# A change to a kernel

A Trainium2 kernel in raw Bass. Each change is traced through the code before it is run; then its result is given, and at the end why.

## The inputs

From the reference program:

~~~python
D_MODEL = 1024
BATCH = 1
SEQ = 256
DEPTH = 2
CHUNK = 64
N_META = 16
EPS = 1e-6
GLA_HEADS = 4
GLA_DV = D_MODEL // 2 // GLA_HEADS
GLA_DK = GLA_DV // 2
GLA_LOWRANK = 16
GLA_TAU = 16.0
FOX_DH = 64
FOX_HEADS = D_MODEL // 2 // FOX_DH
Q_BLOCK = 128
FORGET_BIAS_INIT = 4.0
D_FF = 128 * (-(-8 * D_MODEL // (3 * 128)))
CONV_W = 3
GLA_WIDTH = GLA_HEADS * GLA_DV
FOX_WIDTH = FOX_HEADS * FOX_DH
MIX_WIDTH = GLA_WIDTH + FOX_WIDTH
IN_SIZES = (GLA_HEADS * GLA_DK, GLA_HEADS * GLA_DK, GLA_WIDTH, GLA_WIDTH, GLA_LOWRANK,
            FOX_WIDTH, FOX_WIDTH, FOX_WIDTH, FOX_HEADS)
N_IN = sum(IN_SIZES)
DEPTH_2 = 1
ATTN_HEADS = 8
ATTN_KV_HEADS = 2
ATTN_HEAD_DIM = 64
Q_PER_KV = ATTN_HEADS // ATTN_KV_HEADS
WINDOW = 128
ATTN_BLOCK = WINDOW
ATTN_WIDTH = ATTN_HEADS * ATTN_HEAD_DIM
KV_WIDTH = ATTN_KV_HEADS * ATTN_HEAD_DIM
HGRN_HEADS = 4
HGRN_KEY_DIM = 128
HGRN_VAL_DIM = 128
HGRN_WIDTH = HGRN_HEADS * HGRN_VAL_DIM
HGRN_KEY_WIDTH = HGRN_HEADS * HGRN_KEY_DIM
def setup_inputs(seed=0):
    out = dict(first_inputs(seed))
    for name, value in second_inputs(seed + 1).items():
        if name != "x":
            out[name + "_2"] = value
    return out
def setup_inputs(seed=0):
    import zlib
    import numpy as np
    out = dict(_drawn_inputs(seed))
    spreads = {}
    factors = {'gla_norm': 2.797,
     'ln1_pre_2': 4.45,
     'ln1_post_2': 8.0,
     'ln2_post_2': 36.013,
     'attn_sinks_2': 21.648,
     'attn_out_norm_2': 5.398,
     'hgrn_lb_2': 8.0,
     'hgrn_out_norm_2': 8.0,
     'b_router_group_2': 3.673,
     'b_router_expert_2': 6.757}
    for name, (base, spread) in spreads.items():
        noise = np.random.default_rng([zlib.crc32(name.encode()), seed]).standard_normal(out[name].shape)
        drawn = base * np.exp(spread * noise) if base else spread * noise
        out[name] = __import__('jax').numpy.asarray(drawn.astype(out[name].dtype))
    for name, factor in factors.items():
        out[name] = (out[name] * factor).astype(out[name].dtype)
    return out
~~~

## The kernel

This version passes the check below. Parts that the changes do not touch are left out, as marked.

~~~python
from contextlib import ExitStack
import concourse.bass as bass
from concourse import mybir
F32 = mybir.dt.float32
F32R = mybir.dt.float32r
BF16 = mybir.dt.bfloat16
I32 = mybir.dt.int32
U32 = mybir.dt.uint32
ALU = mybir.AluOpType
ACT = mybir.ActivationFunctionType
AX_X = mybir.AxisListType.X
P = 128
DEPTH = 2
META = 16
T = 272
T2 = 256
D = 1024
KT = D // P
EPS = 1e-6
DFF = 2816
# ... lines 21 to 26 stand in the diff
HG_C = 32
NEXP = 32
OVER = 3
NBLK = NEXP + OVER
# ... lines 31 to 33 left out
SCORE_AT = [0, META, 2 * META + P]
HG_BANK = [5, 7]
HEADS = [0, 4, 1, 5, 2, 6, 3, 7]
CW = 256
# ... lines 38 to 41 left out
IN_AT = {"gq": 0, "gk": 256, "gv": 512, "gr": 1024, "glr": 1536, "fq": 1552, "fk": 2064, "fv": 2576, "ff": 3088}
IN_ORDER = [("fk", 0), ("fq", 0), ("fv", 0), ("fk", 1), ("fq", 1), ("fv", 1),
            ("gk", 0), ("gv", 0), ("gv", 1), ("gr", 0), ("gr", 1), ("gq", 0)]
# ... lines 45 to 47 left out
UP_FROM = [0] * (DEPTH - 1) + [META - 2]
DOWN_FROM = [0] * (DEPTH - 1) + [META]
# ... lines 50 to 52 left out
    at = 0
# ... lines 54 to 62 left out
def gemm_groups():
    out = []
    for l in range(DEPTH):
        out += [("in", l, i) for i in range(len(IN_ORDER))]
# ... lines 67 to 73 left out
def bank_pairs():
    pair, prev, last = {}, {}, {}
# ... lines 76 to 78 left out
        pair[kind, l, i], prev[kind, l, i] = b, last.get(b)
        last[b] = (kind, l, i)
# ... lines 81 to 100 left out
        self.sem, self.order, self.known = sem, order, known
# ... lines 102 to 104 left out
    def event(self, *key):
        self.order.append(self.flat(key))
        return 1
    def after(self, *key):
        return 1 if self.known is None else self.known[self.flat(key)] + 1
def build(nc, A, out, spread, known):
    orders = {}
    with ExitStack() as ctx:
        def sem(name):
            return ctx.enter_context(nc.semaphore(name))
        def signal(name):
            orders[name] = []
            numbers = None if known is None else {k: n for n, k in enumerate(known[name])}
            return Signal(sem("s_" + name), orders[name], numbers)
        top = [-(-nc.sbuf_base // 64) * 64]
        def sb(name, shape, dt=F32, at=None):
            n = 2 if dt == BF16 else 4
            for s in shape[1:]:
                n *= s
            if at is None:
                off, top[0] = top[0], top[0] + -(-n // 32) * 32
            else:
                off, at[0] = at[0], at[0] + -(-n // 32) * 32
                assert at[0] <= at[1], name
            return nc.alloc_sbuf_tensor_at(name, list(shape), dt, offset=off)
# ... lines 130 to 150 left out
        ident, ones_1 = sb("ident", [P, P]), sb("ones_1", [P, P])
        ones_d, ones_v, ones_a, ones_f = (sb(n, [P, P]) for n in ("ones_d", "ones_v", "ones_a", "ones_f"))
        after = sb("after", [P, P])
# ... lines 154 to 159 left out
        sel = sb("sel", [72, FOX_H], F32R)
# ... lines 161 to 183 left out
        late_end = top[0]
        glr1 = sb("glr1", [17, T])
        negc = sb("negc", [72, T], F32R)
# ... lines 187 to 196 stand in the diff
        Pq = sb("Pq", [P, 2, 3, T], at=m)
        m = [pq_at + 4 * 6 * T, late_end]
        part_sum = sb("part_sum", [P, 2, T], at=m)
# ... lines 200 to 209 left out
        m = [ada_at, ada_at + 2 * 8 * CW * 4]
# ... lines 211 to 252 left out
        ps = [ctx.enter_context(nc.psum_tensor(f"ps{i}", [P, 512], F32)) for i in range(8)]
        SUM = ps[7][:, 64:64 + T]
# ... lines 255 to 273 left out
        s_logged = signal("logged")
# ... lines 275 to 295 left out
        s_turned = signal("turned")
        s_pv = signal("pv")
# ... lines 298 to 314 left out
        s_gla_e = signal("gla_e")
# ... lines 316 to 330 left out
        s_drained_act = signal("drained_act")
# ... lines 332 to 346 left out
        s_rec2 = signal("rec2")
        s_routed = signal("routed")
        s_r = signal("r")
# ... lines 350 to 359 stand in the diff
        s_va = signal("va")
        s_a_copied = signal("a_copied")
        s_pt2 = signal("pt2")
        s_prob2 = signal("prob2")
        s_drained_dve = signal("drained_dve")
# ... lines 365 to 398 left out
        def pair(g):
            return PAIR[g]
        ACT_DRAINS = {"gv", "gr", "fv", "fq", "fh", "qh", "gh", "ka", "qa", "ih"}
        def drained(eng, g):
            kind, l, i = g
            if kind in ("out", "down"):
                eng.wait_ge(s_xt.sem, s_xt.after("o" if kind == "out" else "d", l, 2 * i + 1))
            elif kind == "up":
                eng.wait_ge(s_convolved.sem, s_convolved.after(l, i))
            elif kind == "out2":
                eng.wait_ge(s_mixout.sem, s_mixout.after(2 * i + 1))
            else:
                name = (IN_ORDER if kind == "in" else IN2_ORDER)[i][0]
                if name in ACT_DRAINS or name == "gq":
                    eng.wait_ge(s_drained_act.sem, s_drained_act.after(g))
                if name not in ACT_DRAINS:
                    eng.wait_ge(s_drained_dve.sem, s_drained_dve.after(g))
# ... lines 416 to 434 left out
        def pieces(n):
# ... lines 436 to 458 left out
            if kind == "out2":
                cs = slice(CW * i, CW * (i + 1))
# ... lines 461 to 546 left out
        def stat_average(pe, key, i):
# ... lines 548 to 553 left out
            elif i == first and no:
# ... lines 555 to 557 left out
                else:
                    pe.wait_ge(s_logged.sem, s_logged.after(STATS[other][0]))
# ... lines 560 to 567 left out
        def stat_root(act, key):
# ... lines 569 to 574 left out
            act.activation(r, sum_bank(key)[:, 0:w], ACT.Ln, bias=epst[:, 0:1]).then_inc(s_logged.sem, s_logged.event(key))
            act.wait_ge(s_logged.sem, s_logged.after(key))
# ... lines 577 to 611 left out
        def gemm(pe, g, xkey, w, tokens=False, c0=0, order=range(8), between=None):
            if PREV[g]:
                drained(pe, PREV[g])
            b = pair(g)
            js = range(3 if g[0] == "down" else 1)
            k = 0
            for j in js:
                n = CHUNK_NO[(g, j)]
                pe.wait_ge(s_w_lo.sem, s_w_lo.after(CHUNKS[n]))
                h, lo = whi[SLOT[n]], wlo[SLOT[n]]
                nk = k_tiles(n)
                k0 = DOWN_K[j][0] if g[0] == "down" else 0
                fresh = xkey is not None and g[2] == 0
                if g[0] == "down" and g[2] == 0:
                    pe.wait_ge(s_h_lo.sem, s_h_lo.after(g[1], k0 + nk - 1))
                xa, xb = (hhi, hlo) if g[0] == "down" else (xhi, xlo)
                if tokens:
                    tiles = [(ps[b + 1][:, 0:CW], 0), (ps[b][:, 0:CW], META), (ps[b][:, CW:2 * CW], META + P)] \
                        if w == T else [(ps[b][:, 0:CW], 0), (ps[b][:, CW:2 * CW], P)]
                    for no_, (dst, t0) in enumerate(tiles):
                        for k in range(8):
                            if fresh and no_ == 0:
                                pe.wait_ge(s_x_lo.sem, s_x_lo.after(xkey, k))
                            a = slice(t0, t0 + P)
                            mm = product(pe, dst, xa[:, k, a], xb[:, k, a], h[:, k, :], lo[:, k, :], k == 0, k == 7)
                            n_ = len(tiles)
                            if between is not None and (8 * no_ + k) % n_ == n_ - 1:
                                between((8 * no_ + k) // n_)
                else:
                    for at, k in enumerate(order[:nk]):
                        if fresh:
                            pe.wait_ge(s_x_lo.sem, s_x_lo.after(xkey, k))
                        for mt in range(2):
                            c = slice(mt * P, mt * P + P)
                            mm = product(pe, ps[b + mt][:, c0:w], h[:, k, c], lo[:, k, c], xa[:, k0 + k, c0:w],
                                         xb[:, k0 + k, c0:w], at == 0 and j == js[0], at == nk - 1 and j == js[-1])
                        if between is not None:
                            between(k)
                mm.then_inc(s_w_used.sem, s_w_used.event(CHUNKS[n]))
# ... lines 651 to 714 left out
        def _(pool):
# ... lines 716 to 728 left out
            pool.memset(ones_d[:, :], 1.0 / D).then_inc(s_consts.sem, s_consts.event("ident"))
# ... lines 730 to 808 left out
        def _(act):
            def drain(g, dst, src, func=ACT.Copy, last=True, **k):
                i = act.activation(dst, src, func, **k)
                if last:
                    i.then_inc(s_drained_act.sem, s_drained_act.event(g))
            for dst, src in row_dmas[1::2]:
                act.dma_start(dst, src).then_inc(s_prm, 16)
            for l in range(DEPTH):
# ... lines 817 to 834 left out
                def probabilities(s):
                    act.wait_ge(s_nmax.sem, s_nmax.after(l, s, 2))
                    if s >= 2:
                        act.wait_ge(s_turned.sem, s_turned.after(l, s - 2))
                    for q, (q0, qn) in enumerate(TOK):
                        c = s * 3 + q
                        act.activation(Pq[0:qn, s % 2, q, 0:q0 + qn], ps[4][0:qn, SCORE_AT[q]:SCORE_AT[q] + q0 + qn], ACT.Exp, bias=nmx[0:qn, c:c + 1], accum_out=psm[0:qn, c:c + 1]).then_inc(s_pexp.sem, s_pexp.event(l, s, q))
                def turned_copy(h):
# ... lines 843 to 849 stand in the diff
                def mix_hi(k):
                    act.wait_ge(s_mixed.sem, s_mixed.after(l, k))
                    x_hi(act, ("mix", l), k, XN[:, k, :], T)
                for i, (name, h) in enumerate(IN_ORDER):
                    g = ("in", l, i)
                    s = i - 2
                    b = pair(g)
                    full, mt = la[:, 1:3, :].rearrange("p t n -> p (t n)"), la[0:META, 0, :]
# ... lines 858 to 867 stand in the diff
                    elif name == "gr":
                        for t in range(2):
                            drain(g, grT[:, 2 + t, :], ps[b + t][:, 0:T], ACT.Silu, last=(t == 1))
                        act.wait_ge(s_drained_act.sem, s_drained_act.after(("in", l, 9)))
# ... lines 872 to 874 left out
                    elif name == "fq":
                        for t in range(2):
                            drain(g, fqT[:, 2 * h + t, :], ps[b + t][:, 0:T], ACT.Copy, last=(t == 1), scale=0.125)
# ... lines 878 to 881 left out
                    if i == 0:
# ... lines 883 to 889 left out
                        act.activation(negc[64:72, :], fc, ACT.Copy).then_inc(s_fl_steps.sem, s_fl_steps.event("hi", l))
                    if i == 1:
                        act.wait_ge(s_z.sem, s_z.after(l))
                        act.activation(full, ps[6][:, :], ACT.Abs)
                        act.activation(mt, ps[7][0:META, 64:320], ACT.Abs).then_inc(s_z_steps.sem, s_z_steps.event("za", l))
# ... lines 895 to 900 left out
                    if i == 2:
                        act.wait_ge(s_gla_d.sem, s_gla_d.after(l))
                        act.activation(kd[:, 1:3, :].rearrange("p t n -> p (t n)"), ps[6][:, :], ACT.Exp, scale=1 / 16.0)
                        act.activation(kd[0:META, 0, :], ps[7][0:META, 64:320], ACT.Exp, scale=1 / 16.0)
                        act.activation(dec[:, :], ps[7][:, 340:348], ACT.Exp, scale=1 / 16.0).then_inc(s_gla_e.sem, s_gla_e.event(l))
                    if 0 <= s < FOX_H:
# ... lines 907 to 912 stand in the diff
                        turned_copy(s)
                product_done(act, ("in", l, 11))
                mix_hi(4)
                drain(("in", l, 11), gqT[:, 1, :], ps[pair(("in", l, 11)) + 1][:, 0:T], ACT.Copy, scale=0.125)
# ... lines 917 to 941 left out
                for i in range(FT + 2):
                    if i >= FT:
                        split_hi(act, CHUNK_NO[(("up", l, FT - 1), 0)] + 2 + i - FT)
                    if i < FT:
# ... lines 946 to 950 left out
                        for t in range(2):
                            f = i + FT * t
                            o = act.activation(cv[:, i % 2, t, c0:T], ps[pair(g) + t][:, c0:T], ACT.Identity,
# ... lines 954 to 960 left out
                    if i >= 2:
                        act.wait_ge(s_hidden.sem, s_hidden.after(l, i - 2))
                        act.activation(hhi[:, i - 2, c0:T], hf[:, i % 2, c0:T], ACT.Copy).then_inc(s_h_hi.sem, s_h_hi.event(l, i - 2))
# ... lines 964 to 978 left out
            act.activation(RS(("n3",)), RS(("n3",)), ACT.Ln, bias=epst[:, 0:1]).then_inc(s_logged.sem, s_logged.event(("n3",)))
            act.wait_ge(s_logged.sem, s_logged.after(("n3",)))
# ... lines 981 to 995 left out
            def turned_copy2(s):
# ... lines 997 to 999 left out
                act.activation(PT2[:, s % 2, :], ps[4][:, 0:384], ACT.Copy).then_inc(s_pt2.sem, s_pt2.event(s))
# ... lines 1001 to 1007 left out
            def hgrn_root(p):
                act.wait_ge(s_averaged.sem, s_averaged.after(("h", p), 0))
                act.activation(two(bb, p), ps[2 + p][:, :], ACT.Ln, bias=epst[:, 0:1]).then_inc(s_logged.sem, s_logged.event(("h", p)))
                act.wait_ge(s_logged.sem, s_logged.after(("h", p)))
# ... lines 1012 to 1016 left out
            for i, (name, h) in enumerate(IN2_ORDER):
# ... lines 1018 to 1026 left out
                if name == "ka":
                    drain(g, kaT[:, :], ps[b][:, 0:T2], last=False)
                    drain(g, vaT[:, :], ps[b + 1][:, 0:T2])
                elif name == "qa":
                    for t in range(2):
                        drain(g, qaT[:, 2 * h + t, :], ps[b + t][:, 0:T2], ACT.Copy, last=(t == 1), scale=0.125)
                elif name == "ih":
                    drain(g, ih[:, :, CW * h:CW * h + CW], ps[b][:, :].rearrange("p (t n) -> p t n", t=2))
                elif name == "gh":
                    for t in range(2):
                        drain(g, gh[:, 2 * h + t, :], ps[b + t][:, 0:T2], ACT.Copy if h == 0 else ACT.Silu, last=(t == 1))
                else:
                    dst, func = (fh, ACT.Sigmoid) if name == "fh" else (qh, ACT.Silu)
                    if h == 0:
                        for t in range(2):
                            drain(g, dst[:, t, :], ps[b + t][:, 0:T2], last=(t == 1))
                    else:
                        act.wait_ge(s_drained_act.sem, s_drained_act.after(("in2", 0, 2 if name == "fh" else 7)))
                        act.activation(two(dst, 0), two(dst, 0), func)
                        for t in range(2):
                            drain(g, dst[:, 2 + t, :], ps[b + t][:, 0:T2], func, last=(t == 1))
# ... lines 1048 to 1065 left out
                if i == 9:
# ... lines 1067 to 1070 left out
                    act.wait_ge(s_drained_act.sem, s_drained_act.after(g))
                    act.activation(two(gh, 0), two(gh, 0), ACT.Silu).then_inc(s_drained_act.sem, s_drained_act.event("gate"))
# ... lines 1073 to 1092 left out
            for h in range(2):
                for t in range(2):
                    act.wait_ge(s_htk.sem, s_htk.after(h, t))
                    act.activation(htk_hi[:, t, 512 * h:512 * h + 512], ps[2 * t + h][:, :], ACT.Copy).then_inc(s_htk_hi.sem, s_htk_hi.event(h, t))
            split_hi(act, EXPERTS_AT + 2)
            for k in range(KT):
                act.wait_ge(s_sorted.sem, s_sorted.after(k, 0))
                act.activation(Xs_hi[:, k, 0:SLOTS], ps[2 * (k % 4)][:, :], ACT.Copy).then_inc(s_xs_hi.sem, s_xs_hi.event(k))
# ... lines 1101 to 1104 left out
            def take_hi(b):
# ... lines 1106 to 1114 left out
                act.activation(xs_hi[:, b % 2, :, :], Xs_hi[:, :, bass.ds(at, P)].bitcast(F32), ACT.Copy).then_inc(s_slot_hi.sem, s_slot_hi.event(b))
            take_hi(0)
            take_hi(1)
            for b in range(NBLK + 1):
                if b >= 1:
# ... lines 1120 to 1122 left out
                    act.activation(hut_hi[:, (b - 1) % 2, :, :].rearrange("p j n -> p (j n)"), ps[2 + (b - 1) % 2][:, 0:256], ACT.Copy).then_inc(s_hut_hi.sem, s_hut_hi.event(b - 1))
# ... lines 1124 to 1134 left out
                if b >= 1:
# ... lines 1136 to 1138 left out
                    act.activation(Yb[:, (b - 1) % 2, 0:512], ps[4 + 2 * ((b - 1) % 2)][:, :], ACT.Copy).then_inc(s_y_left.sem, s_y_left.event(b - 1))
            act.preload_act_table_set("natural_log_exp_and_others")
            for t in range(2):
                act.wait_ge(s_yl[t], 32)
                act.wait_ge(s_tail_dve.sem, s_tail_dve.after("gates"))
                act.activation(yl[:, t, 0, :], yl[:, t, 0, :], ACT.Copy, scale=rt[:, t, 107:108]).then_inc(s_tail_act.sem, s_tail_act.event("tail_a", t))
# ... lines 1145 to 1151 left out
        def _(dve):
# ... lines 1153 to 1158 left out
            for l in range(DEPTH):
# ... lines 1160 to 1171 left out
                split_lo(dve, CHUNK_NO[(("in", l, 0), 0)] + 1)
                def maxima(s):
                    dve.wait_ge(s_scores.sem, s_scores.after(l, s))
                    for q, (q0, qn) in enumerate(TOK):
# ... lines 1176 to 1186 stand in the diff
                        dve.wait_ge(s_pexp.sem, s_pexp.after(l, s, q))
                        dve.reciprocal(pri[0:qn, c:c + 1], psm[0:qn, c:c + 1]).then_inc(s_recip.sem, s_recip.event(l, s, q))
                    for q, (q0, qn) in enumerate(TOK):
                        c = s * 3 + q
                        dve.wait_ge(s_recip.sem, s_recip.after(l, s, q))
                        v = Pq[0:qn, s % 2, q, 0:q0 + qn]
                        dve.tensor_scalar(v, v, pri[0:qn, c:c + 1], None, ALU.mult).then_inc(s_prob.sem, s_prob.event(l, s, q))
                def fox_out(j):
                    dve.wait_ge(s_pv.sem, s_pv.after(l, 2 * j + 1))
# ... lines 1196 to 1214 left out
                for i, (name, h) in enumerate(IN_ORDER):
                    g = ("in", l, i)
                    s = i - 2
                    b = pair(g)
                    if i == 10:
                        for c in range(2):
                            state(c)
                    if 0 <= s < FOX_H:
                        maxima(s)
# ... lines 1224 to 1231 stand in the diff
                        for t in range(2):
# ... lines 1233 to 1238 stand in the diff
                                dve.tensor_copy(sel[r0:r0 + 8, :], ident[r0:r0 + 8, r0:r0 + 8])
                        dve.wait_ge(s_small_glr.sem, s_small_glr.after(l))
                        dve.tensor_copy(glr1[0:16, :], ps[6][0:16, 0:T]).then_inc(s_glr.sem, s_glr.event(l))
# ... lines 1242 to 1249 left out
                    if i == 1:
                        split_lo(dve, CHUNK_NO[(g, 0)] + 2)
                        dve.wait_ge(s_z_steps.sem, s_z_steps.after("zc", l))
                        full, mt = la[:, 1:3, :].rearrange("p t n -> p (t n)"), la[0:META, 0, :]
                        dve.scalar_tensor_tensor(full, ps[6][:, :], 0.0, full, ALU.min, ALU.subtract)
                        dve.scalar_tensor_tensor(mt, ps[7][0:META, 64:320], 0.0, mt, ALU.min, ALU.subtract).then_inc(s_la.sem, s_la.event(l))
# ... lines 1256 to 1274 stand in the diff
                    if i == 10:
                        for c in range(2, 5):
                            state(c)
# ... lines 1278 to 1291 left out
                def residual(kind, tag, i, last_chunk):
# ... lines 1293 to 1299 left out
                    for t in range(2):
                        c0 = DOWN_FROM[l] if kind == "down" else 0
                        o = dve.tensor_tensor(XT[:, 2 * i + t, c0:T], ps[pair(g) + t][:, c0:T], XT[:, 2 * i + t, c0:T], ALU.add)
# ... lines 1303 to 1316 left out
                for i in range(FT + 2):
                    if i >= FT:
                        split_lo(dve, CHUNK_NO[(("up", l, FT - 1), 0)] + 2 + i - FT)
                    if i < FT:
# ... lines 1321 to 1324 left out
                        for t in range(2):
                            dve.scalar_tensor_tensor(cv[:, s, t, c0 + 1:T], ps[pair(g) + t][:, c0:T - 1], col("conv_w", (l * 3 + 1) * 2 * FT + i + FT * t), cv[:, s, t, c0 + 1:T], ALU.mult, ALU.add).then_inc(s_tap1.sem, s_tap1.event(l, i, t))
# ... lines 1327 to 1362 left out
            for k in range(KT):
                dve.scalar_tensor_tensor(XT[:, k, META:T], XT[:, k, META:T], col("final_norm", k), RS(("nf",)), ALU.mult, ALU.mult).then_inc(s_xt.sem, s_xt.event(("f",), k))
            dve.wait_ge(s_xt.sem, s_xt.after(("f",), KT - 1))
            def modulated(key, n_, sh):
                dve.wait_ge(s_gsc.sem, s_gsc.after())
                dve.wait_ge(s_rooted.sem, s_rooted.after(key))
                for i in range(KT + 2):
                    if i < KT:
                        dve.scalar_tensor_tensor(XN[:, i, 0:T2], XT[:, i, META:T], gsc[:, n_, i:i + 1], RS(key), ALU.mult, ALU.mult).then_inc(s_scaled_n.sem, s_scaled_n.event(key, i))
# ... lines 1372 to 1433 left out
            def hgrn_gate(h):
                dve.wait_ge(s_scaled2.sem, s_scaled2.after(h))
                if h < 2:
                    dve.wait_ge(s_drained_act.sem, s_drained_act.after("gate"))
                else:
                    dve.wait_ge(s_drained_act.sem, s_drained_act.after(("in2", 0, 10)))
# ... lines 1440 to 1442 left out
            for i, (name, h) in enumerate(IN2_ORDER):
# ... lines 1444 to 1458 left out
                if i == 3:
                    dve.wait_ge(s_drained_act.sem, s_drained_act.after(g))
# ... lines 1461 to 1470 left out
                if i == 8:
                    dve.wait_ge(s_drained_act.sem, s_drained_act.after(g))
# ... lines 1473 to 1530 left out
            def post_norm(key, n_, tag):
                dve.wait_ge(s_rooted.sem, s_rooted.after(key))
                for i in range(KT + 1):
# ... lines 1534 to 1539 left out
                    dve.tensor_tensor(XT[:, k, META:T], XT[:, k, META:T], XN[:, k, 0:T2], ALU.add).then_inc(s_xt.sem, s_xt.event((tag,), k))
# ... lines 1541 to 1546 left out
            for k in range(KT):
                dve.scalar_tensor_tensor(XN[:, k, 0:T2], XT[:, k, META:T], gsc[:, 2, k:k + 1], RS(("n5",)), ALU.mult, ALU.mult).then_inc(s_scaled_n.sem, s_scaled_n.event(("n5",), k))
# ... lines 1549 to 1559 left out
            def row_of(n, src, cs):
                r(dve.tensor_copy(inv[:, cs], src))
                r(dve.tensor_scalar(skip[:, cs], inv[:, cs], 0.0, 1.0e6, ALU.is_equal, ALU.mult))
                dve.scalar_tensor_tensor(dest[:, cs], inv[:, cs], -1.0, skip[:, cs], ALU.add, ALU.add).then_inc(s_dest.sem, s_dest.event(n))
# ... lines 1564 to 1626 left out
            for h in range(2):
                for t in range(2):
                    dve.wait_ge(s_htk_hi.sem, s_htk_hi.after(h, t))
                    cs = slice(512 * h, 512 * h + 512)
                    dve.tensor_tensor(htk_lo[:, t, cs], ps[2 * t + h][:, :], htk_hi[:, t, cs].bitcast(F32), ALU.subtract).then_inc(s_htk_lo.sem, s_htk_lo.event(h, t))
# ... lines 1632 to 1711 left out
            for t in range(2):
                dve.wait_ge(s_tail_act.sem, s_tail_act.after("tail_rt", t))
                for h in range(2):
                    if t == 0:
                        dve.wait_ge(s_gain.sem, s_gain.after(h))
                    cs = slice(512 * h, 512 * h + 512)
                    dve.scalar_tensor_tensor(yl[:, t, 1, cs], yl[:, t, 1, cs], ss[:, t:t + 1], ps[6 + h][:, :], ALU.mult, ALU.mult).then_inc(s_tail_dve.sem, s_tail_dve.event("tail_n", t, h))
                for h in range(2):
                    dve.wait_ge(s_tail_dve.sem, s_tail_dve.after("tail_n", t, h))
                    dve.wait_ge(s_resid.sem, s_resid.after(t, h))
                    cs = slice(512 * h, 512 * h + 512)
                    dve.tensor_tensor(yl[:, t, 1, cs], ps[2 * t + h][:, :], yl[:, t, 1, cs], ALU.add).then_inc(s_tail_dve.sem, s_tail_dve.event("done", t, h))
        @block.tensor
        def _(pe):
            pe.wait_ge(s_consts.sem, s_consts.after("ident"))
            pe.wait_ge(s_x, 48)
            for k in range(KT):
                if k >= 4:
                    pe.wait_ge(s_xt.sem, s_xt.after(("x0",), k - 4))
                for t, (a, w) in enumerate(TOK):
                    o = pe.transpose(ps[1 + k % 4][:, a:a + w], xs[0:w, t, k * P:k * P + P], ident[0:w, 0:w])
# ... lines 1733 to 1737 left out
            for b in range(RBLK):
                k = min(P, NROWS - b * P)
                o = pe.transpose(ps[0][:, b * P:b * P + k], prm[0:k, b, :], ident[0:k, 0:k])
            o.then_inc(s_prm_turned.sem, s_prm_turned.event())
            pe.wait_ge(s_consts.sem, s_consts.after("first"))
            for l in range(DEPTH):
                key = ("n1", l)
                def scores(s, qs):
                    h, p, hb = s, s // 2, 64 * (s % 2)
# ... lines 1747 to 1750 left out
                    if s % 4 == 0:
                        drained(pe, ("in", l, 3 * (s // 4)))
                        drained(pe, ("in", l, 3 * (s // 4) + 1))
                    for q in qs:
                        q0, qn = TOK[q]
                        end, a = q0 + qn, SCORE_AT[q]
                        pe.matmul(ps[4][0:qn, a:a + end], fqT[hb:hb + 64, p, q0:end], fkT[hb:hb + 64, p, 0:end], start=True, stop=False)
# ... lines 1758 to 1761 left out
                def turn_head(h):
                    if h == 0:
                        pe.wait_ge(s_gla_e.sem, s_gla_e.after(l))
                        if l == 0:
# ... lines 1766 to 1784 stand in the diff
                        pe.wait_ge(s_fox_o.sem, s_fox_o.after(l, j - 1))
# ... lines 1786 to 1799 stand in the diff
                    bank, at, part = GLA_U[c]
                    for p in range(2):
                        for hh in range(2):
                            c0 = at + p * P
                            o = pe.matmul(ps[bank][64 * hh:64 * hh + 64, c0:c0 + P], kd[rows, t, p * P + 64 * hh:p * P + 64 * hh + 64],
                                          gvt[rows, t, (2 * p + hh) * P:(2 * p + hh + 1) * P], start=True, stop=True)
                    if c in (1, 3, 4):
                        o.then_inc(s_gla_u.sem, s_gla_u.event(l, part))
                def gla_out(h, c):
                    p, hb = h // 2, 64 * (h % 2)
                    t, r0_, rn = GLA_CHUNKS[c]
                    pe.wait_ge(s_state.sem, s_state.after(l, c, p))
                    q0 = TOK[t][0] + r0_
                    o = pe.matmul(ps[GLA_BANK[h]][:, q0:q0 + rn], ST[hb:hb + 64, p, c, :], gqT[hb:hb + 64, p, q0:q0 + rn],
# ... lines 1814 to 1826 stand in the diff
                    if 4 <= i < 4 + FOX_H and k == 1:
                        values_rest(i - 4)
                    if 3 <= i < 3 + FOX_H and k == 3:
                        turn_head(i - 3)
                    if 3 <= i < 3 + FOX_H and k == 4:
                        turn_meta(i - 3)
                    if 2 <= i < 2 + FOX_H and k == 5:
                        scores(i - 2, (0, 1))
# ... lines 1835 to 1841 stand in the diff
                        gla_increment(1)
                    if i == 11 and k == 2:
                        pe.wait_ge(s_pt_copied.sem, s_pt_copied.after(l, FOX_H - 1))
                        gla_increment(2)
                        gla_increment(4)
                    if i == 11 and k == 3:
                        for p in range(2):
# ... lines 1849 to 1858 stand in the diff
                            pe.wait_ge(s_small, SMALL_ALL)
                        pe.wait_ge(s_logged.sem, s_logged.after(key))
                        for k in range(KT):
# ... lines 1862 to 1865 left out
                    if i == 1:
                        pe.wait_ge(s_glr.sem, s_glr.after(l))
                        pe.wait_ge(s_fz.sem, s_fz.after(l))
                        A_, B_, M_ = slice(META, META + P), slice(META + P, T), slice(0, META)
                        pe.matmul(ps[6][:, 0:256], glr1[:, A_], wa1[:, l, :], start=True, stop=True)
                        pe.matmul(ps[6][:, 256:512], glr1[:, B_], wa1[:, l, :], start=True, stop=True)
                        pe.matmul(ps[7][0:META, 64:320], glr1[:, M_], wa1[:, l, :], start=True, stop=True).then_inc(s_z.sem, s_z.event(l))
                    if i == 2:
# ... lines 1874 to 1876 left out
                        pe.matmul(ps[7][0:META, 64:320], after[0:META, 0:META], la[0:META, 0, :], start=True, stop=True)
# ... lines 1878 to 1882 left out
                drained(pe, ("in", l, 10))
                pe.wait_ge(s_drained_dve.sem, s_drained_dve.after(("in", l, 11)))
# ... lines 1885 to 1887 left out
                def gla_average(k):
                    if k == 4:
                        pe.wait_ge(s_drained_act.sem, s_drained_act.after(("in", l, 11)))
# ... lines 1891 to 1900 left out
                for i in range(4):
                    if i == 0:
                        gemm(pe, ("out", l, i), ("mix", l), T, order=(4, 5, 6, 7, 0, 1, 2, 3), between=gla_average)
                    else:
                        gemm(pe, ("out", l, i), ("mix", l), T)
# ... lines 1906 to 1908 left out
                pe.wait_ge(s_logged.sem, s_logged.after(("n2", l)))
# ... lines 1910 to 1919 left out
                pe.wait_ge(s_logged.sem, s_logged.after(key))
                mod_columns(pe, 3 * l + 2)
            def scores2(s):
                h = HEADS[s]
                j, g_ = h % 4, h // 4
                hb = 64 * g_
                if s:
                    pe.wait_ge(s_pt2.sem, s_pt2.after(s - 1))
                if s in (0, 4):
                    drained(pe, ("in2", 0, 1 + s))
# ... lines 1930 to 1986 left out
            def within2(k):
                if i == 2 and k == 2:
                    drained(pe, ("in2", 0, 0))
# ... lines 1990 to 1997 left out
                if i == 7 and k == 4:
                    drained(pe, ("in2", 0, 4))
                    drained(pe, ("in2", 0, 6))
# ... lines 2001 to 2009 left out
                if i == 10 and k in (4, 5):
                    drained(pe, ("in2", 0, 9))
# ... lines 2012 to 2039 left out
            pe.wait_ge(s_logged.sem, s_logged.after(("h", 1)))
# ... lines 2041 to 2052 left out
            pe.wait_ge(s_logged.sem, s_logged.after(("n5",)))
            for i in range(4):
                drained(pe, ("out2", 0, i))
# ... lines 2056 to 2081 left out
            pe.matmul(ps[6][:, P + NEXP:P + 2 * NEXP], nbS[:, :], ident[0:NEXP, 0:NEXP], start=True, stop=True).then_inc(s_moe_sums.sem, s_moe_sums.event("ranked"))
# ... lines 2083 to 2119 left out
            def narrow(b):
# ... lines 2121 to 2129 left out
                for j in range(2):
                    for h in range(2):
                        d = ps[4 + 2 * (b % 2) + h][:, :]
                        cs = slice(512 * h, 512 * h + 512)
# ... lines 2134 to 2191 left out
~~~

## The check

Each version is built for the chip and then run in the instruction-level simulator with its race detector on. The run must end, and the outputs must be finite and agree with the reference within bounds. A version can fail by a data race, a semaphore race, a deadlock, NaN or inf, wrong values, a read of memory that it has not written, or a refusal by the build. The simulator fills memory that was never written with NaN and refuses most reads of bytes that still belong to an earlier tile.

## Change 1, to the kernel above

~~~diff
--- before.py
+++ after.py
@@ -21,6 +21,8 @@
 FT = DFF // P
 FOX_H = 8
 TOK = [(0, META), (META, P), (META + P, P)]
+TAIL = T - 2 * P
+PT_AT = (0, T, 2 * T - P)
 GLA_CHUNKS = [(0, 0, META), (1, 0, 64), (1, 64, 64), (2, 0, 64), (2, 64, 64)]
 ATT_H = 8
 HG_H = 4
@@ -187,10 +189,11 @@
         nmx, psm, pri = sb("nmx", [P, 24]), sb("psm", [P, 24]), sb("pri", [P, 24])
         assert top[0] <= nc.sbuf_usable_end
         m = [mix_at, mix_end]
-        gkt, gvt, fvt = sb("gkt", [P, 3, 256], at=m), sb("gvt", [P, 3, 512], at=m), sb("fvt", [P, 3, 512], at=m)
+        gvt, fvt = sb("gvt", [P, 3, 512], at=m), sb("fvt", [P, 3, 512], at=m)
+        ft = sb("ft", [P, 2, T], at=m)
         gqT, grT = sb("gqT", [P, 2, T], at=m), sb("grT", [P, 4, T], at=m)
         fqT, fkT = sb("fqT", [P, 4, T], at=m), sb("fkT", [P, 4, T], at=m)
-        PTs, PTm = sb("PTs", [P, 2, 384], at=m), sb("PTm", [META, 2, T], at=m)
+        PTs, PTm = sb("PTs", [P, 2, PT_AT[2]], at=m), sb("PTm", [TAIL, 2, TAIL], at=m)
         la, kd, ST = sb("la", [P, 3, 256], at=m), sb("kd", [P, 3, 256], at=m), sb("ST", [P, 2, 5, P], at=m)
         dec = sb("dec", [P, 8], at=m)
         m = [pq_at, pq_at + 4 * 6 * T]
@@ -350,10 +353,8 @@
         s_r_exp = signal("r_exp")
         s_glr = signal("glr")
         s_la = signal("la")
-        s_kd = signal("kd")
         s_negc = signal("negc")
         s_pt_copied = signal("pt_copied")
-        s_ptm_copied = signal("ptm_copied")
         s_prob = signal("prob")
         s_ke = signal("ke")
         s_ke_copied = signal("ke_copied")
@@ -843,7 +844,8 @@
                     act.wait_ge(s_turned.sem, s_turned.after(l, h))
                     if h >= 2:
                         act.wait_ge(s_pv.sem, s_pv.after(l, h - 2))
-                    act.activation(PTs[:, h % 2, :], ps[5][:, 0:384], ACT.Copy).then_inc(s_pt_copied.sem, s_pt_copied.event(l, h))
+                    act.activation(PTm[:, h % 2, :], ps[5][0:TAIL, PT_AT[2]:PT_AT[2] + TAIL], ACT.Copy)
+                    act.activation(PTs[:, h % 2, :], ps[5][:, 0:PT_AT[2]], ACT.Copy).then_inc(s_pt_copied.sem, s_pt_copied.event(l, h))
                 def fox_square(j):
                     act.wait_ge(s_fox_o.sem, s_fox_o.after(l, j))
                     stat_square(act, ("f", l, j), 0, XN[:, 4 + j, :])
@@ -858,10 +860,9 @@
                     if name in ACT_DRAINS:
                         product_done(act, g)
                     if name in ("gv", "fv"):
-                        t = gvt if name == "gv" else fvt
-                        cs = slice(CW * h, CW * h + CW)
-                        drain(g, t[:, 1:3, cs], ps[b][:, :].rearrange("p (t n) -> p t n", t=2), last=False)
-                        drain(g, t[0:META, 0, cs], ps[b + 1][0:META, 0:CW])
+                        for t in range(2):
+                            o = act.activation(ft[:, t, :], ps[b + t][:, 0:T], ACT.Copy)
+                        o.then_inc(s_drained_act.sem, s_drained_act.event("features", g))
                     elif name == "gr" and h == 0:
                         for t in range(2):
                             drain(g, grT[:, t, :], ps[b + t][:, 0:T], ACT.Copy, last=(t == 1))
@@ -907,6 +908,12 @@
                         probabilities(s)
                     if i < 11:
                         split_hi(act, CHUNK_NO[(g, 0)] + 2)
+                    if name in ("gv", "fv"):
+                        act.wait_ge(s_turned.sem, s_turned.after("features", g))
+                        t, big, small = (gvt, 1, 0) if name == "gv" else (fvt, 0, 2)
+                        cs = slice(CW * h, CW * h + CW)
+                        drain(g, t[:, big:big + 2, cs], ps[b][:, :].rearrange("p (t n) -> p t n", t=2), last=False)
+                        drain(g, t[0:META, small, cs], ps[b + 1][0:META, 0:CW])
                     if i in (4, 6, 8, 10):
                         fox_square((i - 4) // 2)
                     if 0 <= s < FOX_H:
@@ -1176,11 +1183,6 @@
                         c = s * 3 + q
                         dve.tensor_reduce(nmx[0:qn, c:c + 1], ps[4][0:qn, SCORE_AT[q]:SCORE_AT[q] + q0 + qn], AX_X,
                                           ALU.max, negate=True).then_inc(s_nmax.sem, s_nmax.event(l, s, q))
-                def meta_copy(h):
-                    dve.wait_ge(s_turned.sem, s_turned.after(l, h))
-                    if h >= 2:
-                        dve.wait_ge(s_pv.sem, s_pv.after(l, h - 2))
-                    dve.tensor_copy(PTm[:, h % 2, :], SUM[0:META, :]).then_inc(s_ptm_copied.sem, s_ptm_copied.event(l, h))
                 def normalise(s):
                     for q, (q0, qn) in enumerate(TOK):
                         c = s * 3 + q
@@ -1224,8 +1226,10 @@
                     if name not in ACT_DRAINS:
                         product_done(dve, g)
                     if name == "gk":
-                        dve.tensor_copy(gkt[:, 1:3, :], ps[b][:, :].rearrange("p (t n) -> p t n", t=2))
-                        dve.tensor_copy(gkt[0:META, 0, :], ps[b + 1][0:META, 0:CW]).then_inc(s_drained_dve.sem, s_drained_dve.event(g))
+                        dve.wait_ge(s_turned.sem, s_turned.after("features", ("in", l, 5)))
+                        for t in range(2):
+                            o = dve.tensor_copy(ft[:, t, :], ps[b + t][:, 0:T])
+                        o.then_inc(s_drained_dve.sem, s_drained_dve.event("features", g))
                     elif name == "gq":
                         dve.tensor_scalar(gqT[:, 0, :], ps[b][:, 0:T], 0.125, None, ALU.mult).then_inc(s_drained_dve.sem, s_drained_dve.event(g))
                     elif name == "fk":
@@ -1233,6 +1237,9 @@
                             o = dve.tensor_copy(fkT[:, 2 * h + t, :], ps[b + t][:, 0:T])
                         o.then_inc(s_drained_dve.sem, s_drained_dve.event(g))
                     if i == 0:
+                        for s_ in range(2):
+                            dve.memset(Pq[0:META, s_, 0, META:P], 0.0)
+                            dve.memset(Pq[:, s_, 1, META + P:2 * P], 0.0)
                         if l == 0:
                             dve.wait_ge(s_consts.sem, s_consts.after("first"))
                             for r0 in (0, 64):
@@ -1256,19 +1263,17 @@
                         if l == 0:
                             dve.wait_ge(s_bc.sem, s_bc.after())
                             dve.tensor_copy(bc44[:, :], ps[5][:, 0:44]).then_inc(s_bc44.sem, s_bc44.event())
-                    if i == 6:
-                        dve.wait_ge(s_gla_e.sem, s_gla_e.after(l))
-                        dve.wait_ge(s_drained_dve.sem, s_drained_dve.after(g))
-                        dve.tensor_tensor(kd[:, 1:3, :], kd[:, 1:3, :], gkt[:, 1:3, :], ALU.mult)
-                        dve.tensor_tensor(kd[0:META, 0, :], kd[0:META, 0, :], gkt[0:META, 0, :], ALU.mult).then_inc(s_kd.sem, s_kd.event(l))
                     if 0 <= s < FOX_H:
                         normalise(s)
                     if i in (4, 6, 8, 10):
                         fox_out((i - 4) // 2)
                     if i < 11:
                         split_lo(dve, CHUNK_NO[(g, 0)] + 2)
-                    if 0 <= s < FOX_H:
-                        meta_copy(s)
+                    if name == "gk":
+                        dve.wait_ge(s_gla_e.sem, s_gla_e.after(l))
+                        dve.wait_ge(s_turned.sem, s_turned.after("features", g))
+                        dve.tensor_tensor(kd[:, 1:3, :], kd[:, 1:3, :], ps[b][:, :].rearrange("p (t n) -> p t n", t=2), ALU.mult)
+                        dve.tensor_tensor(kd[0:META, 0, :], kd[0:META, 0, :], ps[b + 1][0:META, 0:CW], ALU.mult).then_inc(s_drained_dve.sem, s_drained_dve.event(g))
                     if i in (5, 7, 9):
                         fox_norm((i - 5) // 2)
                     ada_pieces(dve, l, "in", i)
@@ -1766,19 +1771,19 @@
                             pe.wait_ge(s_bc44.sem, s_bc44.after())
                     else:
                         pe.wait_ge(s_pt_copied.sem, s_pt_copied.after(l, h - 1))
-                        pe.wait_ge(s_ptm_copied.sem, s_ptm_copied.after(l, h - 1))
                     pe.wait_ge(s_prob.sem, s_prob.after(l, h, 2))
                     pr = Pq[:, h % 2, :, :]
-                    pe.transpose(ps[5][:, 0:P], pr[:, 1, META:META + P], ident[:, :])
-                    pe.transpose(ps[5][:, P:2 * P], pr[:, 2, META:META + P], ident[:, :])
-                    pe.transpose(ps[5][:, 2 * P:3 * P], pr[:, 2, META + P:T], ident[:, :])
+                    at = PT_AT[1] + META - P
+                    pe.transpose(ps[5][:, at:at + P], pr[:, 1, P:2 * P], ident[:, :])
+                    at = PT_AT[2] + TAIL - P
+                    pe.transpose(ps[5][0:TAIL, at:at + P], pr[:, 2, 2 * P:T], ident[:, :])
+                    at = PT_AT[1] + META
+                    pe.transpose(ps[5][:, at:at + P], pr[:, 2, P:2 * P], ident[:, :])
                 def turn_meta(h):
                     pr = Pq[:, h % 2, :, :]
-                    if h in (3, 5, 7):
-                        pe.wait_ge(s_logged.sem, s_logged.after(("f", l, (h - 3) // 2)))
-                    pe.transpose(SUM[0:META, 0:META], pr[0:META, 0, 0:META], ident[0:META, 0:META])
-                    pe.transpose(SUM[0:META, META:META + P], pr[:, 1, 0:META], ident[:, :])
-                    pe.transpose(SUM[0:META, META + P:T], pr[:, 2, 0:META], ident[:, :]).then_inc(s_turned.sem, s_turned.event(l, h))
+                    pe.transpose(ps[5][:, 0:META], pr[0:META, 0, 0:P], ident[0:META, 0:META])
+                    pe.transpose(ps[5][:, META:META + P], pr[:, 1, 0:P], ident[:, :])
+                    pe.transpose(ps[5][:, META + P:T], pr[:, 2, 0:P], ident[:, :]).then_inc(s_turned.sem, s_turned.event(l, h))
                 def values(h):
                     j, hb = h // 2, 64 * (h % 2)
                     if h % 2 == 0 and j:
@@ -1786,14 +1791,13 @@
                     if h % 4 == 0:
                         drained(pe, ("in", l, 2 + 3 * (h // 4)))
                     pe.wait_ge(s_pt_copied.sem, s_pt_copied.after(l, h))
-                    pe.wait_ge(s_ptm_copied.sem, s_ptm_copied.after(l, h))
-                    pe.matmul(ps[6][hb:hb + 64, 0:T], fvt[0:META, 0, 64 * h:64 * h + 64], PTm[:, h % 2, :], start=True, stop=False)
+                    pe.matmul(ps[6][hb:hb + 64, 0:T], fvt[:, 0, 64 * h:64 * h + 64], PTs[:, h % 2, 0:T], start=True, stop=False)
                 def values_rest(h):
                     hb = 64 * (h % 2)
                     d = ps[6][hb:hb + 64, :]
                     cs = slice(64 * h, 64 * h + 64)
-                    pe.matmul(d[:, META:T], fvt[:, 1, cs], PTs[:, h % 2, 0:2 * P], start=False, stop=False)
-                    pe.matmul(d[:, META + P:T], fvt[:, 2, cs], PTs[:, h % 2, 2 * P:3 * P], start=False, stop=True).then_inc(s_pv.sem, s_pv.event(l, h))
+                    pe.matmul(d[:, P:T], fvt[:, 1, cs], PTs[:, h % 2, PT_AT[1]:PT_AT[2]], start=False, stop=False)
+                    pe.matmul(d[:, 2 * P:T], fvt[0:TAIL, 2, cs], PTm[:, h % 2, :], start=False, stop=True).then_inc(s_pv.sem, s_pv.event(l, h))
                 def gla_increment(c):
                     t, r0_, rn = GLA_CHUNKS[c]
                     rows = slice(r0_, r0_ + rn)
@@ -1814,13 +1818,27 @@
                                   start=True, stop=True)
                     if c == 4:
                         o.then_inc(s_gla_o.sem, s_gla_o.event(l, h))
+                def turn_features(g):
+                    b, name = pair(g), IN_ORDER[g[2]][0]
+                    if name == "gk":
+                        pe.wait_ge(s_drained_dve.sem, s_drained_dve.after("features", g))
+                    else:
+                        pe.wait_ge(s_drained_act.sem, s_drained_act.after("features", g))
+                    big, small = (0, 2 * P) if name == "fv" else (META, 0)
+                    for t in range(2):
+                        for u in range(2):
+                            c = big + P * u
+                            pe.transpose(ps[b][:, CW * u + P * t:CW * u + P * t + P], ft[:, t, c:c + P], ident[:, :])
+                        o = pe.transpose(ps[b + 1][0:META, P * t:P * t + P], ft[:, t, small:small + META], ident[:, :])
+                    o.then_inc(s_turned.sem, s_turned.event("features", g))
                 def within(k):
+                    if k == 2 and i and IN_ORDER[i - 1][0] in ("gk", "gv", "fv"):
+                        turn_features(("in", l, i - 1))
                     if k == 0 and i in (6, 8, 10):
-                        pe.wait_ge(s_ptm_copied.sem, s_ptm_copied.after(l, i - 4))
                         stat_average(pe, ("f", l, (i - 6) // 2), 0)
                     if i == 9 and k < 4:
                         if k == 0:
-                            pe.wait_ge(s_ptm_copied.sem, s_ptm_copied.after(l, 5))
+                            pe.wait_ge(s_logged.sem, s_logged.after(("f", l, 1)))
                         mod_columns(pe, 3 * l, (2 * k, 2 * k + 1))
                     if 4 <= i < 4 + FOX_H and k == 0:
                         values(i - 4)
@@ -1835,7 +1853,7 @@
                     if 2 <= i < 2 + FOX_H and k == 6:
                         scores(i - 2, (2,))
                     if i == 10 and k == 5:
-                        pe.wait_ge(s_kd.sem, s_kd.after(l))
+                        drained(pe, ("in", l, 6))
                         drained(pe, ("in", l, 8))
                         pe.wait_ge(s_pexp.sem, s_pexp.after(l, FOX_H - 1, 2))
                         gla_increment(0)
@@ -1849,10 +1867,9 @@
                             pe.wait_ge(s_state.sem, s_state.after(l, 1, p))
                         gla_increment(3)
                     if i == 11 and k == 6:
-                        pe.wait_ge(s_ptm_copied.sem, s_ptm_copied.after(l, FOX_H - 1))
                         stat_average(pe, ("f", l, 3), 0)
                 for i, (name, h) in enumerate(IN_ORDER):
-                    gemm(pe, ("in", l, i), key, T, tokens=name in ("gk", "gv", "fv"), between=within)
+                    gemm(pe, ("in", l, i), key, T, between=within)
                     s = i - 2
                     if i == 0:
                         if l == 0:
~~~

### Trace

1. Hunks in order.
 - Constants: `TAIL` = 272−256 = 16, `PT_AT` = (0, 272, 416).
 - Mix arena: `gkt` goes, `ft` [P,2,272] comes, `PTs` becomes [P,2,416], `PTm` [16,2,16].
 - Signals `s_kd` and `s_ptm_copied` go.
 - ACT `turned_copy`: two copies out of `ps[5]`.
 - ACT gv/fv: features to `ft`, then a second drain after `s_turned` "features".
 - DVE: `meta_copy` goes; gk goes through `ft`; `Pq` is zero-filled at i=0; the kd multiply moves and reads PSUM.
 - PE: `turn_head`, `turn_meta`, `values`, `values_rest` re-tiled; new `turn_features`; waits in `within` replaced; `tokens=` dropped from the "in" gemm.

2. Space. `gkt` returned 3072 bytes and `PTm` 2176−128 = 2048. `ft` takes 2176, and `PTs` grows 3072→3328. The net is −2688 bytes in the mix arena, so the assert on `at[1]` is not endangered.

3. Softmax transposes. Query blocks are tokens 0–15, 16–143 and 144–271. Target: keys 0–127 at columns 0–271, keys 128–255 for queries 128–271 at 272–415, keys 256–271 for queries 256–271 at 416–431.
 - First transpose: at = 272+16−128 = 160. Query 16 lands at 160 and query 128 at 272; columns 160–271 are junk.
 - Second: at = 416+16−128 = 304, on 16 partitions. Query 256 lands at 416; 304–415 is junk.
 - Third: at = 288, filling 288–415 and overwriting that junk.
 - `turn_meta` fills 0–15, 16–143 and 144–271, overwriting the first junk.
 Every column of 0–415 is valid, as is 416–431 on 16 partitions. The bank ends at 512, so all offsets fit.

4. Are the extra `Pq` columns written? Block 0 is read at 0:128 but ACT writes 0:16. Block 1 is read at 0:256 but ACT writes 0:144. The memsets cover `Pq[0:META, s_, 0, META:P]` and `Pq[:, s_, 1, META + P:2 * P]`, both slots, in each layer. `normalise` touches only 0:q0+qn, so the zeros persist over all eight heads. ACT's ranges are disjoint from the memsets. The memsets carry no increment, but PE waits for `s_prob`, raised by later DVE instructions; the Trainium skill's VectorE page says the next operation starts only once the pipe has emptied. The declaration shown gives `Pq` its whole arena, and gemm 0 has finished when DVE reaches i=0. This closes.

5. Values. `values` uses keys 0–127: `fvt[:, 0]` against 272 columns, start. `values_rest` adds 144 columns (416−272) at d[128:272], then 16 at d[256:272] with `fvt[0:TAIL, 2]` and a [16,16] `PTm`. Shapes agree, and the starting matmul set the bits of all 272 columns, so the two later ones accumulate. Causality holds: later keys reach only later queries, with zeros or masked scores elsewhere.

6. Feature turn. The gemm leaves feature tile t in `ps[b+t][:,0:272]`, copied to `ft[:,t]`. For fv, big=0 and small=256: slots 0 and 1 get tokens 0–127 and 128–255, slot 2 gets 256–271, as step 5 needs. For gk/gv, big=16 and small=0 match `GLA_CHUNKS`. Output column 256u+128t unpacks by "(t n)" into slot u, feature 128t. Operands are fp32 and each output stays in one bank. The kd multiply has a single PSUM input, which VectorE permits.

7. `ft` is single-buffered. Its writers are i=2, 5 (ACT), 6 (DVE), 7, 8 (ACT).
 - i=5 after i=2: ACT has waited for "features" of 2.
 - i=6: DVE waits for "features" of ("in", l, 5).
 - i=7: does ACT wait for the gk turn? There is no direct wait. The turn of 6 sits at k=2 of gemm 7, and `product_done(act, g)` waits for product 7, whose last matmul comes later. The body of `product_done` is left out. The tensor-engine page states that matmuls complete in program order, so completion of gemm 7 covers the transposes.
 - i=8 waited for 7's turn.

8. Bank reuse for features. `turn_features` waits for the "features" event after both PSUM copies. The second drain waits for `s_turned`. A later gemm on the pair calls `drained`, whose event is raised only by the final drain (ACT for fv/gv, the kd multiply on DVE for gk). Lines 76–78 are left out, so the alternation itself is not printed. Each signal has one incrementing engine: PE for `s_turned`, ACT and DVE for the drains.

9. Is there a cycle? ACT trip 2 waits for gemm 3, k=2. That gemm needs chunk 3, split at trip 1, and the features already signalled. DVE trip 6 issues the feature copies, then `fox_out(1)` waits for head 3 at gemm 7, k=1; `split_lo` follows, then the wait for k=2 of gemm 7. Gemm 7 needs drained(5), from ACT trip 5 after gemm 6 k=2, and chunk 7, split at trip 5. Gemm 8 waits for drained(6), raised after gemm 7 k=2. ACT trip 8 waits for gemm 9 k=2; gemm 9 needs "logged" (f,1), whose average is at gemm 8 k=0 with squares from ACT trip 6. The existing `turned_copy` already waited for k=4 of the same following gemm, so these k=2 waits reach no further into PE. No cycle appears in printed lines.

10. `ps[5]` reuse. `turn_head(h)` waits for `s_pt_copied` of h−1, now raised by the second of two ACT copies; ACT is in order, so `PTm`'s read and write are covered. Overwriting `PTs`/`PTm` waits for `s_pv` of h−2, raised on the tail matmul that reads `PTm`. At i=11, gla increments 2 and 4 wait for the copy of head 7.

11. `ps[7]` after the removed waits. Average (f,0) at gemm 6 follows `s_gla_e`, awaited by `turn_head(0)` in gemm 3. For (f,1) at gemm 8 the old wait for logged (f,0) sat in `turn_meta(3)`. Does anything replace it? Gemm 8 needs the DVE event of product 6, and DVE ran `fox_norm(0)` in trip 5, which uses the root of (f,0); its wait is in left-out lines. `stat_average` also prints an `s_logged` wait, though its branch conditions are partly left out. (f,2) follows the explicit wait for logged (f,1) in gemm 9. (f,3) at k=6 of gemm 11 follows `s_state` of chunk 1 at k=3, raised by DVE trip 10, after `fox_norm(2)`. This holds unless those unseen waits are absent.

12. kd ordering. `drained(pe, ("in", l, 6))` waits for the event on the second multiply, after `s_gla_e` and the feature turn. It replaces `s_kd`, and gvt is covered by drained(8). No printed line still names a removed signal.

13. Weighing. No certain fault is found. The riskiest new access is ACT's write of `ft` at i=7 over the gk features, closed by `product_done(act, g)` with in-order matmul completion. Next is the `ps[7]` chain of step 11, partly in unseen lines. The forecast is a pass.

Verdict before the run: it passes the check (chance of passing: 79 in 100).

### Result

The version passed the check. It also gave the right result on a Trainium2 chip.

## Why change 1 passed

A near version failed with a data race:

~~~text
PsumBankConflict: PSUM bank conflict (core 0): Activation READ(ps5) and the earlier DVE READ(ps5) both use PSUM bank 5, partitions 0-31, and nothing orders them: the earlier instruction is DVE instruction #57 and engine Activation is only synchronized with DVE instructions through #55.
Prior Instruction I-4066 : DVE TensorCopy wait:S[s_turned]>=2 out=[dt.float32@PTm_119_set:[[32, 16], [1, 16]]] in=[dt.float32@ps5_set+416:[[512, 16], [1, 16]]]  update:S[s_ptm_copied]++1
[cut]
~~~

From that version to this one (the hunks that bear on the fault; 3 others are left out):

~~~diff
--- before.py
+++ after.py
@@ -846,4 +845,5 @@
                     if h >= 2:
                         act.wait_ge(s_pv.sem, s_pv.after(l, h - 2))
+                    act.activation(PTm[:, h % 2, :], ps[5][0:TAIL, PT_AT[2]:PT_AT[2] + TAIL], ACT.Copy)
                     act.activation(PTs[:, h % 2, :], ps[5][:, 0:PT_AT[2]], ACT.Copy).then_inc(s_pt_copied.sem, s_pt_copied.event(l, h))
                 def fox_square(j):
@@ -1184,9 +1184,4 @@
                         dve.tensor_reduce(nmx[0:qn, c:c + 1], ps[4][0:qn, SCORE_AT[q]:SCORE_AT[q] + q0 + qn], AX_X,
                                           ALU.max, negate=True).then_inc(s_nmax.sem, s_nmax.event(l, s, q))
-                def meta_copy(h):
-                    dve.wait_ge(s_turned.sem, s_turned.after(l, h))
-                    if h >= 2:
-                        dve.wait_ge(s_pv.sem, s_pv.after(l, h - 2))
-                    dve.tensor_copy(PTm[:, h % 2, :], ps[5][0:TAIL, PT_AT[2]:PT_AT[2] + TAIL]).then_inc(s_ptm_copied.sem, s_ptm_copied.event(l, h))
                 def normalise(s):
                     for q, (q0, qn) in enumerate(TOK):
@@ -1280,6 +1275,4 @@
                         dve.tensor_tensor(kd[:, 1:3, :], kd[:, 1:3, :], ps[b][:, :].rearrange("p (t n) -> p t n", t=2), ALU.mult)
                         dve.tensor_tensor(kd[0:META, 0, :], kd[0:META, 0, :], ps[b + 1][0:META, 0:CW], ALU.mult).then_inc(s_drained_dve.sem, s_drained_dve.event(g))
-                    if 0 <= s < FOX_H:
-                        meta_copy(s)
                     if i in (5, 7, 9):
                         fox_norm((i - 5) // 2)
~~~

The easiest place to break was bank 5. After the change the turned probabilities of a head all lie in `ps[5]`: `PTs`' source in columns 0–415 and `PTm`'s in columns 416–431 on 16 partitions. Two copies must leave that bank, and both touch partitions 0–31.

The line that keeps it right is `act.activation(PTm[:, h % 2, :], ps[5][0:TAIL, PT_AT[2]:PT_AT[2] + TAIL], ACT.Copy)`, issued on the same engine as the `PTs` copy. One engine's in-order queue then makes both reads, and no second engine reads the bank at that moment.

The near version put the small copy on DVE, in `meta_copy`, behind `s_turned` and, from head 2 on, `s_pv` of head h−2. ACT's `turned_copy` waited on the same events, so nothing ordered the two. The message names it: Activation READ(ps5) against DVE READ(ps5), bank 5, partitions 0-31, DVE's source `ps5_set+416`, incrementing `s_ptm_copied`. Disjoint columns do not help.

The deciding rule is in the message, and the Trainium skill's PSUM page agrees: two engines on one bank and quadrant collide, reads against reads included. In the older layout, DVE's `meta_copy` read `SUM`, in `ps[7]`, while ACT read `ps[5]`; separate banks protected it.

The trace in hindsight. The forecast was right. Step 10 comes nearest: "now raised by the second of two ACT copies; ACT is in order" covers reuse of `ps[5]`. It did not ask whether another engine reads bank 5 at the same time, and step 13 ranked `ft` as riskiest instead.

Step 4's "the next operation starts only once the pipe has emptied" is false as a fence: the VectorE page calls it "not a data-visibility fence". The protection printed is the later `s_prob` increments, with other DVE operations between.

Steps 7, 8, 9 and 11 rested partly on left-out lines (`product_done`, the bank alternation, `fox_norm`'s wait); the pass settles those doubts for the simulator, and the chip run gave right results. Other recounts hold: 3072+2048−2176−256 = 2688 net.

To carry over. When a change moves data that two engines copy out into one PSUM bank, check for accesses by both engines to the same bank and quadrant that one shared event releases, reads against reads included; either put both copies on one engine or order them.
